# A change to a kernel

A Trainium2 kernel in Tile for eight cores. Each change is traced through the code before it is run; then its result is given, and at the end why.

## The inputs

From the reference program:

~~~python
D_MODEL = 1024
BATCH = 1
SEQ = 256
DEPTH = 2
N_MIXERS = 2
N_POOL_LAYERS = (DEPTH + 1) // 2
N_DN_LAYERS = DEPTH // 2
RMS_EPS = 1e-6
POOL_WINDOWS = (2, 4, 8, 16)
POOL_GROUPS = len(POOL_WINDOWS)
POOL_GROUP_DIM = D_MODEL // POOL_GROUPS
DN_HEAD_DIM = 128
DN_HEADS = D_MODEL // DN_HEAD_DIM
DN_KEY_DIM = DN_HEADS * DN_HEAD_DIM
DN_CONV = 4
DN_CHUNK = 64
DN_IN_DIM = 4 * DN_KEY_DIM + 2 * DN_HEADS
DENSE_FF = 2816
N_EXPERTS = 8
TOP_K = 2
EXPERT_FF = 3584
kernel_name = "hybrid_pool_gdn_moe_trunk"
_drawn_inputs = setup_float32
def setup_float32(seed: int = 0) -> dict:
    key = jax.random.key(0)
    ks = jax.random.split(key, 24)
    f32 = jnp.float32
    D = D_MODEL
    NP, ND = N_POOL_LAYERS, N_DN_LAYERS
    def nrm(k, shape, fan_in):
        return jax.random.normal(k, shape, f32) * (fan_in ** -0.5)
    def gain(k, shape):
        return 1.0 + 0.05 * jax.random.normal(k, shape, f32)
    dt = jnp.exp(jax.random.uniform(ks[10], (ND, DN_HEADS), f32,
                                    minval=math.log(1e-3), maxval=math.log(1e-1)))
    return {
        "x": jax.random.normal(ks[0], (BATCH, SEQ, D), f32),
        "norm_mix_g": gain(ks[1], (DEPTH, D)),
        "norm_ffn_g": gain(ks[2], (DEPTH, D)),
        "pool_w_in": nrm(ks[3], (NP, D, D), D),
        "pool_w_group": nrm(ks[4], (NP, POOL_GROUPS, POOL_GROUP_DIM, POOL_GROUP_DIM), POOL_GROUP_DIM),
        "pool_scale": gain(ks[5], (NP, D)),
        "dn_w_in": nrm(ks[6], (ND, D, DN_IN_DIM), D),
        "dn_conv_w": nrm(ks[7], (ND, DN_CONV, 3 * DN_KEY_DIM), DN_CONV),
        "dn_a_log": jnp.log(jax.random.uniform(ks[8], (ND, DN_HEADS), f32, minval=1.0, maxval=16.0)),
        "dn_dt_bias": dt + jnp.log(-jnp.expm1(-dt)),
        "dn_norm_g": gain(ks[9], (ND, DN_HEAD_DIM)),
        "dn_w_out": nrm(ks[11], (ND, DN_KEY_DIM, D), DN_KEY_DIM),
        "ffn_w_gate": nrm(ks[12], (NP, D, DENSE_FF), D),
        "ffn_w_up": nrm(ks[13], (NP, D, DENSE_FF), D),
        "ffn_w_down": nrm(ks[14], (NP, DENSE_FF, D), DENSE_FF),
        "moe_router_w": nrm(ks[15], (ND, D, N_EXPERTS), D),
        "moe_router_b": 0.01 * jax.random.normal(ks[16], (ND, N_EXPERTS), f32),
        "moe_w_gate": nrm(ks[17], (ND, N_EXPERTS, D, EXPERT_FF), D),
        "moe_w_up": nrm(ks[18], (ND, N_EXPERTS, D, EXPERT_FF), D),
        "moe_w_down": nrm(ks[19], (ND, N_EXPERTS, EXPERT_FF, D), EXPERT_FF),
        "final_norm_g": gain(ks[20], (D,)),
    }
def setup_float32(seed=0):
    import zlib
    import numpy as np
    out = dict(_drawn_inputs(seed))
    spreads = {}
    factors = {'moe_router_b': 2.815}
    for name, (base, spread) in spreads.items():
        noise = np.random.default_rng([zlib.crc32(name.encode()), seed]).standard_normal(out[name].shape)
        drawn = base * np.exp(spread * noise) if base else spread * noise
        out[name] = __import__('jax').numpy.asarray(drawn.astype(out[name].dtype))
    for name, factor in factors.items():
        out[name] = (out[name] * factor).astype(out[name].dtype)
    return out
def setup_inputs():
    return {k: jnp.asarray(v).astype(jnp.bfloat16) for k, v in setup_float32(0).items()}
~~~

## The kernel

This version passes the check below. Parts that the changes do not touch are left out, as marked.

~~~python
import numpy as np
import ml_dtypes
import concourse.bass as bass
from concourse import mybir
ALL = ("core_a", "core_b", "hbm")
F32 = mybir.dt.float32
BF = mybir.dt.bfloat16
I32 = mybir.dt.int32
OP = mybir.AluOpType
AF = mybir.ActivationFunctionType
GROUPS = [list(range(8))]
EPS = 1e-6
CAP = 96
def input_shard_spec():
    return {
        "pool_w_in": (None, None, ("core_a", "core_b")),
        "pool_w_group": (None, ("core_a", "core_b"), None, "hbm"),
        "pool_scale": (None, ALL),
        "dn_a_log": (None, ALL),
        "dn_dt_bias": (None, ALL),
        "dn_w_out": (None, None, ALL),
        "ffn_w_gate": (None, None, ALL),
        "ffn_w_up": (None, None, ALL),
        "ffn_w_down": (None, ALL, None),
        "moe_w_gate": (None, ALL, None, None),
        "moe_w_up": (None, ALL, None, None),
        "moe_w_down": (None, ALL, None, None),
    }
def _tables():
    bf = ml_dtypes.bfloat16
    t = np.arange(256)
    band = np.zeros((8, 256, 256), np.float32)
    for c in range(8):
        w = (2, 4, 8, 16)[c // 2]
        for o in range(256):
            lo = max(0, o - w + 1)
            band[c, lo : o + 1, o] += 1.0 / min(o + 1, w)
        band[c, t, t] -= 1.0
    mlow = np.zeros((8, 8), np.float32)
    for c in range(8):
        mlow[c, :c] = 1
    return band.astype(bf), mlow
def kernel(tc, ins, outs):
    nc = tc.nc
    band_np, mlow_np = _tables()
    band_d = nc.inline_tensor(band_np, name="k_band")
    mlow_d = nc.inline_tensor(mlow_np, name="k_mlow")
    pid = nc.partition_id()
# ... lines 49 to 55 stand in the diff
        def __init__(self, eng):
            self.eng, self.held, self.last = eng, False, None
        def hold(self, on):
            self.held, self.last = on, None
        def __getattr__(self, name):
            f = getattr(self.eng, name)
            def call(*a, **kw):
                d = f(*a, **kw)
                if self.held:
                    if self.last is not None:
                        link(d, self.last, mybir.DependencyClass.NoSync, "order")
                    self.last = d
                return d
            return call
    V, S, T, G = (Pinned(e) for e in (nc.vector, nc.scalar, nc.tensor, nc.gpsimd))
    def link(d, dep, kind, why):
        tc.add_manual_dep(
            d.ins, dep.ins.name,
            mybir.DependencyInfo(kind, mybir.DependencyReason.DATA),
            reason=why,
        )
    since, tabled = [], [None]
    def act(*a, **kw):
        d = S.activation(*a, **kw)
        if tabled[0] is not None:
            link(d, tabled[0], mybir.DependencyClass.NoSync, "table")
        since.append(d)
        return d
    def table(name):
        p = S.preload_act_table_set(name)
        for d in since:
            link(p, d, mybir.DependencyClass.NoSync, "table")
        if tabled[0] is not None:
            link(p, tabled[0], mybir.DependencyClass.NoSync, "table")
        since.clear()
        tabled[0] = p
        return p
    def wload(out_, in_, dep=None):
        d = nc.sync.dma_start(out=out_, in_=in_)
        if dep is not None:
            link(d, dep, mybir.DependencyClass.Sync, "pace")
        if last_w[0] is not None:
# ... lines 98 to 100 left out
    ident = persist.tile([128, 128], BF, name="ident")
# ... lines 102 to 104 left out
    hT = [persist.tile([128, 8, 256], BF, name="hT%d" % i, tag="hT", bufs=2) for i in range(2)]
    hown = persist.tile([128, 256], F32, name="hown")
    ones_1 = persist.tile([128, 128], BF, name="ones_1")
# ... lines 108 to 115 left out
    def keep(t_, base, mult, pattern, fill, op=OP.is_ge):
        G.affine_select(out=t_, in_=t_, compare_op=op, fill=fill, base=base, pattern=pattern, channel_multiplier=mult)
    def upper(t_, strict, fill):
        keep(t_, -strict, -1, [[1, 128]], fill)
    def lower(t_, strict, fill):
        keep(t_, -strict, 1, [[-1, 128]], fill)
    def blocks(t_, n, fill):
        keep(t_, 0, 1, [[-n, 128 // n], [0, n]], fill)
        keep(t_, n - 1, -1, [[n, 128 // n], [0, n]], fill)
    G.memset(ident[:], 1.0)
    upper(ident[:], 0, 0.0)
    lower(ident[:], 0, 0.0)
    G.memset(epsc[:], EPS)
    G.memset(ones8[:], 1.0)
    early = tc.alloc_tile_pool(name="early", bufs=1, side="left")
    dn = tc.alloc_tile_pool(name="dn", bufs=1, side="right")
    rb = dn.tile([128, 256], F32, name="rb")
# ... lines 133 to 136 left out
    def warm(n, dep, w=128):
        p_ = ptile([128, 128])
        for _ in range(2 * n):
            d = T.matmul(p_[:, 0:w], ones_1[:], ones_1[:, 0:w], start=True, stop=True)
# ... lines 141 to 144 left out
    V.memset(ones_1[:], 1.0)
# ... lines 146 to 159 left out
    dwin = dn.tile([128, 8, 528], BF, name="dwin")
# ... lines 161 to 178 left out
    def gu_chunks(i, step=2):
        return [
            (t_[:, kk : kk + step], d_[:, kk : kk + step, 896 * i : 896 * i + 896])
            for kk in range(0, 8, step)
            for t_, d_ in ((gate_w[i], wg_d), (up_w[i], wu_d))
        ]
    def pump(n, dep):
        for _ in range(min(n, len(pending))):
            o_, i_ = pending.pop(0)
            wload(o_, i_, dep)
# ... lines 189 to 191 left out
    def mask(name, value, pool=dn):
        t_ = pool.tile([128, 128], BF, name=name)
        G.memset(t_[:], value)
        return t_
# ... lines 196 to 198 left out
    nlow = mask("nlow", 0.0)
    lower(nlow[:], 1, NEG)
# ... lines 201 to 203 left out
    nupi = mask("nupi", 0.0)
    upper(nupi[:], 0, NEG)
    bds = [mask("bd%d" % n, 1.0) for n in (16, 32, 64, 128)]
    for t_, n in zip(bds, (16, 32, 64)):
        blocks(t_[:], n, 0.0)
    offs = [dn.tile([128, 128], BF, name="off%d" % n) for n in (16, 32, 64)]
    for i in range(3):
        G.tensor_tensor(offs[i][:], bds[i + 1][:], bds[i][:], OP.subtract)
# ... lines 212 to 217 left out
    for t_ in sels:
        G.memset(t_[:], 0.0)
# ... lines 220 to 229 left out
    for e_ in (V, S, T):
        e_.hold(True)
    pg_ = ptile([128, 32], BF)
    px = [ptile([128, n, 256], BF) for n in (3, 3, 2)]
    def flip(tt):
        for k in range(8):
            T.transpose(px[k // 3][:, k % 3, tt * 128 : tt * 128 + 128], xs[:, tt, k * 128 : k * 128 + 128], ident[:])
    flip(0)
    T.transpose(pg_[:], grow[:], ident[0:32, 0:32])
    V.tensor_copy(gains[:], pg_[:])
    flip(1)
    for tt in range(2):
        act(junk[:], xs[:, tt, :], AF.Square, accum_out=ss0[:, tt : tt + 1])
    for k in range(8):
        if k > 5:
            act(xgT[:, k, :], px[k // 3][:, k % 3, :], AF.Copy, scale=mix_g0[:, k : k + 1])
        else:
            V.tensor_scalar(xgT[:, k, :], px[k // 3][:, k % 3, :], mix_g0[:, k : k + 1], None, OP.mult)
    act(r0[:], ss0[:], AF.Ln, scale=1.0 / 1024, bias=epsc[:])
    act(r0[:], r0[:], AF.Exp, scale=-0.5)
    pu = [ptile([128, 256]) for _ in range(2)]
    for tt in range(2):
# ... lines 252 to 254 left out
    for i, row in enumerate((16, 8, 24)):
# ... lines 256 to 259 left out
    ps = ptile([128, 256], BF)
    for tt in range(2):
        T.transpose(ps[:, tt * 128 : tt * 128 + 128], xo[:, tt, :], ident[:])
    V.tensor_scalar(u[:, 0, :], pu[0][:], r0[:, 0:1], None, OP.mult)
    act(u[:, 1, :], pu[1][:], AF.Copy, scale=r0[:, 1:2])
    act(xoT[:], ps[:], AF.Copy)
    xog = early.tile([128, 256], F32, name="xog")
    act(xog[:], ps[:], AF.Copy, scale=gown[:, 0:1])
    pm = [ptile([128, 256]) for _ in range(2)]
    for tt in range(2):
# ... lines 270 to 272 left out
    act(mT[:, 1, :], pm[1][:], AF.Copy)
    pp = ptile([128, 256])
    for j in range(2):
        mm = T.matmul(pp[:], pg[:, j, :], mT[:, j, :], start=j == 0, stop=j == 1)
    def send0(t_):
        V.scalar_tensor_tensor(t_[:], pp[:], scg[:], xog[:], OP.mult, OP.add)
        V.scalar_tensor_tensor(hown[:], pp[:], scf[:], xoT[:], OP.mult, OP.add)
    def gained(i):
        t_ = persist.tile([128, 256], F32, name="hgain%d" % i, tag="hgain")
        G.tensor_scalar(t_[:], hown[:], gown[:, i : i + 1], None, OP.mult)
        return t_
    def resend(ps, i, hg):
        def f(t_):
            V.scalar_tensor_tensor(t_[:], ps[:], gown[:, i : i + 1], hg[:], OP.mult, OP.add)
            V.tensor_tensor(hown[:], ps[:], hown[:], OP.add)
        return f
    for e_ in (V, S, T):
        e_.hold(False)
    warm(5, mm)
    def share(i, dst, send, nwarm=0):
        rows.append(persist.tile([8, 256], F32, name="rows%d" % i, tag="rows", bufs=2))
        rown = persist.tile([1, 256], F32, name="rown%d" % i, tag="rown")
        hsend = persist.tile([128, 256], BF, name="hsend%d" % i, tag="hsend")
        send(hsend)
        act(sqo[:], hown[:], AF.Square)
        p_ = ptile([1, 256])
        mm = T.matmul(p_[:], ones_1[:, 0:1], sqo[:], start=True, stop=True)
        if nwarm:
            warm(nwarm, mm)
        mark = act(rown[:], p_[:], AF.Copy)
        with tc.collective(replica_groups=GROUPS, shared_outs=[dst, rows[i][:]], sems=2) as cc:
            a = cc.remote_dma_broadcast_einops(dst, hsend[:], remote_sem=cc.sems[0], repeat="R p f -> S p R f")
            b = cc.remote_dma_broadcast_einops(rows[i][:], rown[:], remote_sem=cc.sems[1], repeat="R p f -> S (R p) f")
            cc.wait_inc(cc.sems[0], a, acquire=[dst])
            cc.wait_inc(cc.sems[1], b, acquire=[rows[i][:]])
        return mark
    def rms_row(i):
        p_ = ptile([128, 256])
        T.matmul(p_[:], ones8[:], rows[i][:], start=True, stop=True)
        act(lrow[:], p_[:], AF.Ln, scale=1.0 / 1024, bias=epsc[:])
        act(rb[:], lrow[:], AF.Exp, scale=-0.5)
    def rms_col(i, lc):
        p_ = ptile([128, 2])
        for tt in range(2):
            T.matmul(p_[:, tt : tt + 1], rows[i][:, tt * 128 : tt * 128 + 128], ones8[:, 0:1], start=True, stop=True)
        act(lc[:], p_[:], AF.Ln, scale=1.0 / 1024, bias=epsc[:])
        act(rc[:], lc[:], AF.Exp, scale=-0.5)
# ... lines 320 to 326 stand in the diff
    wload(fdown[:, 0:2, :], fd[0:256].rearrange("(p j) c -> p j c", j=2), mark)
    wload(dwin[:, :, 512:528], win[:, 4096:4112].rearrange("(k p) c -> p k c", p=128))
    wload(alog[:], ins["dn_a_log"].broadcast_to([128, 1]))
    wload(dtb[:], ins["dn_dt_bias"].broadcast_to([128, 1]))
    wload(crow[:], ins["dn_conv_w"][0].rearrange("j (s h c) -> (j s) h c", s=3, c=128)[:, bass.ds(pid, 1), :].rearrange("a o c -> a (o c)"))
    for s in (1, 2, 0, 3):
        wload(
            dwin[:, :, s * 128 : s * 128 + 128],
            win[:, s * 1024 : s * 1024 + 1024].rearrange("(k p) c -> p k c", p=128)[:, :, bass.ds(pid * 128, 128)],
        )
    pump(3, None)
    fact = early.tile([128, 3, 256], BF, name="fact")
    part = early.tile([128, 8, 256], BF, name="part")
    parts_in = early.tile([128, 8, 256], BF, name="parts_in")
    for e_ in (V, S, T):
        e_.hold(True)
    def ffn_in(m):
        n = min(128, 352 - 128 * m)
        ps = ptile([128, 2, 256])
        for i, w in enumerate((fgate, fup)):
            for k in range(8):
                T.matmul(ps[0:n, i, :], w[:, k, m:256:2] if m < 2 else w[:, k, 256:352], hT[0][:, k, :], start=k == 0, stop=k == 7)
        gu = early.tile([128, 2, 256], BF, name="gu", bufs=2)
        V.tensor_tensor(gu[0:n, 0], ps[0:n, 0], rb[0:n], OP.mult)
        V.tensor_tensor(gu[0:n, 1], ps[0:n, 1], rb[0:n], OP.mult)
        sg = early.tile([128, 256], BF, name="sg", bufs=2)
        act(sg[0:n], gu[0:n, 0, :], AF.Silu)
        return V.tensor_tensor(fact[0:n, m, :], sg[0:n], gu[0:n, 1, :], OP.mult)
    def ffn_out(m):
        n = min(128, 352 - 128 * m)
        for j in range(8):
            mm = T.matmul(pd[j // 2][:, j % 2, :], fdown[0:n, m, j * 128 : j * 128 + 128], fact[0:n, m, :], start=False, stop=m == 2 and j % 2 == 1)
            if m == 2 and j % 2:
                if j % 4 == 1:
                    V.tensor_copy(part[:, j - 1 : j + 1, :], pd[j // 2][:])
                else:
                    mark = act(part[:, j - 1 : j + 1, :], pd[j // 2][:], AF.Copy)
        return mm
    rms_row(0)
    table("silu_and_others")
    ffn_in(0)
    ffn_in(1)
# ... lines 369 to 372 left out
    mm = ffn_out(2)
    for e_ in (V, S, T):
        e_.hold(False)
    with tc.collective(replica_groups=GROUPS, shared_outs=[parts_in[:]], sems=1) as cc:
        inc = cc.remote_dma_broadcast_einops(parts_in[:], part[:], remote_sem=cc.sems[0], rearrange="R p S f -> S p R f")
        cc.wait_inc(cc.sems[0], inc, acquire=[parts_in[:]])
    warm(21, mm)
    mark = mm
# ... lines 381 to 386 left out
    ps = ptile([128, 256])
    for r in range(8):
        mm = T.matmul(ps[:], ident[:], parts_in[:, r, :], start=r == 0, stop=r == 7)
    warm(9, mm)
    send1 = resend(ps, 1, hg)
    mark = share(1, hT[1][:], send1, 11)
    early.release()
    latel = tc.alloc_tile_pool(name="latel", bufs=1, side="left", reuse_waits="tile")
# ... lines 395 to 397 left out
    def down_chunks(q, cuts=(0, 7, 14, 21, 28)):
        return [
            (down_w[q // 2][:, q % 2, a:b, :], wd_d[:, a:b, 256 * q : 256 * q + 256])
            for a, b in zip(cuts, cuts[1:])
# ... lines 402 to 404 left out
        link(d, mark, mybir.DependencyClass.NoSync, "idle")
        return d
    dwab = dn.tile([128, 8, 2], BF, name="dwab")
    idle(V.tensor_copy(dwab[:, :, 0], dwin[:, :, bass.ds(pid + 520, 1)].rearrange("p a o -> p (a o)")))
    idle(V.tensor_scalar(dwab[:, :, 1], dwin[:, :, bass.ds(pid + 512, 1)].rearrange("p a o -> p (a o)"), -1.0, None, OP.mult))
    expa = dn.tile([128, 2], F32, name="expa")
    idle(act(expa[:, 0:1], alog[:], AF.Exp))
    idle(V.tensor_scalar(expa[:, 1:2], expa[:, 0:1], -1.0, None, OP.mult))
    dtb2 = dn.tile([128, 2], F32, name="dtb2")
    G.memset(dtb2[:], 0.0)
    idle(V.tensor_copy(dtb2[:, 0:1], dtb[:]))
    cwf = dn.tile([128, 12], F32, name="cwf")
    ps = ptile([128, 12], BF)
    T.transpose(ps[:], crow[:], ident[0:12, 0:12])
    idle(V.tensor_copy(cwf[:], ps[:]))
    dg = dn.tile([128, 12, 128], BF, name="dg")
    for i in (1, 4, 7, 10):
        idle(V.tensor_scalar(dg[:, i, :], ident[:], cwf[:, i : i + 1], None, OP.mult))
    uneg = dn.tile([128, 128], F32, name="uneg")
    idle(V.tensor_scalar(uneg[:], uincl[:], expa[:, 1:2], None, OP.mult))
    aneg = dn.tile([128, 128], F32, name="aneg")
    idle(V.tensor_copy(aneg[:], expa[:, 1:2].broadcast_to([128, 128])))
    onesp = dn.tile([128, 2, 128], F32, name="onesp")
    G.memset(onesp[:, 0], 1.0)
    G.memset(onesp[:, 1], -1.0)
    spad = dn.tile([128, 3, 260], BF, name="spad")
    G.memset(spad[:], 0.0)
    epsq = dn.tile([128, 128], BF, name="epsq")
    G.memset(epsq[:], 128 * 128 * EPS)
    epso = dn.tile([128, 1], F32, name="epso")
    G.memset(epso[:], 128 * EPS * EPS)
    ngf = dn.tile([128, 1], F32, name="ngf")
    for i in (2, 5, 8, 11, 0, 3, 6, 9):
        idle(G.tensor_scalar(dg[:, i, :], ident[:], cwf[:, i : i + 1], None, OP.mult))
    pump(15, mark)
    h2 = hT[1]
    def flat(t):
        return t[:].rearrange("p a b -> p (a b)")
    def project(s):
        p_ = ptile([128, 256])
        for k in range(8):
            T.matmul(p_[:], dwin[:, k, s * 128 : s * 128 + 128], h2[:, k, :], start=k == 0, stop=k == 7)
        return p_
    def filler(n, w=128):
        for _ in range(n):
            T.matmul(wps[:, 0:w], ones_1[:], ones_1[:, 0:w], start=True, stop=True)
    def both(m):
        return m.unsqueeze(1).broadcast_to([128, 2, 128])
    def coeff(ones, rhs, m_):
        p_ = ptile([128, 2, 128])
        T.matmul(flat(p_), ones, flat(rhs), start=True, stop=False)
        for tt in range(2):
            T.matmul(p_[:, tt, :], ident[:], m_, start=False, stop=tt == 1)
        return p_
    def expo(name, p_, bias):
        e_ = dn.tile([128, 2, 128], BF, name=name)
        for tt in range(2):
            act(e_[:, tt, :], p_[:, tt, :], AF.Exp, bias=bias[:, tt : tt + 1])
        return e_
    def conv(s):
        p_ = ptile([128, 256])
        for j in range(4):
            T.matmul(p_[:], dg[:, j * 3 + s, :], spad[:, s, 1 + j : 257 + j], start=j == 0, stop=j == 3)
        return p_
    def sg_tile():
        return dn.tile([128, 256], F32, name="sge", tag="sge", bufs=2)
    def sg1(e_, src):
        act(e_[:], src, AF.Exp, scale=-1.0)
    def sg2(e_):
        act(e_[:], e_[:], AF.Ln, bias=1.0)
    def sg3(e_):
        act(e_[:], e_[:], AF.Exp, scale=-1.0)
    def dtile(name, w=128):
        return dn.tile([128, 2, w], BF, name=name)
    def evac(eng, dst, src):
        if eng is S:
            act(dst, src, AF.Copy)
        else:
            V.tensor_copy(dst, src)
    def evac2(eng, dst, src):
        for tt in range(2):
            evac(eng, dst[:, tt, :], src[:, tt, :])
    act3 = dn.tile([128, 3, 256], BF, name="act3")
    xab = dn.tile([128, 2, 2], F32, name="xab")
    nab = dn.tile([128, 2, 2], F32, name="nab")
    sp = dn.tile([128, 2, 2], F32, name="sp")
    nsb = dn.tile([128, 2], F32, name="nsb")
    a1 = dn.tile([128, 2, 128], F32, name="a1")
    a2 = dn.tile([128, 2, 128], F32, name="a2")
    gcs = dn.tile([128, 3], F32, name="gcs")
    ngc = dn.tile([128, 2], F32, name="ngc")
    alc = dn.tile([128, 2], F32, name="alc")
    sqk = dn.tile([128, 256], BF, name="sqk")
    sqq = dn.tile([128, 256], BF, name="sqq")
    krow = lrow
    kn = dn.tile([128, 256], BF, name="kn")
    beta = dn.tile([128, 2], F32, name="beta")
    kds = dn.tile([128, 1], F32, name="kds")
# ... lines 503 to 511 stand in the diff
    rms_col(1, lcol)
    pab = ptile([128, 2, 2])
    for tt in range(2):
        for k in range(8):
            T.matmul(pab[:, tt, :], h2[:, k, tt * 128 : tt * 128 + 128], dwab[:, k, :], start=k == 0, stop=k == 7)
    for tt in range(2):
        V.scalar_tensor_tensor(xab[:, tt, :], pab[:, tt, :], rc[:, tt : tt + 1], dtb2[:], OP.mult, OP.add)
    V.scalar_tensor_tensor(nab[:], xab[:], -1.0, xab[:], OP.mult, OP.min)
    pck = conv(1)
    ek = sg_tile()
    sg1(ek, pck[:])
    act(nab[:], nab[:], AF.Exp)
    sg2(ek)
    act(nab[:], nab[:], AF.Ln, bias=1.0)
# ... lines 526 to 555 stand in the diff
    for tt in range(2):
# ... lines 557 to 574 stand in the diff
        for tt in range(2):
            T.matmul(pa[:, tt, :], Nx[:, tt, :], Bx[:, tt, :], start=True, stop=True)
# ... lines 577 to 594 stand in the diff
        T.matmul(px[:, tt, :], ident[:], ident[:], start=True, stop=False)
        T.matmul(px[:, tt, :], ident[:], N1[:, tt, :], start=False, stop=False)
        T.matmul(px[:, tt, :], ident[:], N2[:, tt, :], start=False, stop=False)
        T.matmul(px[:, tt, :], B1[:, tt, :], N2[:, tt, :], start=False, stop=True)
    B4, N4, X1 = dtile("B4"), dtile("N4"), dtile("X1")
# ... lines 600 to 635 stand in the diff
    py = ptile([128, 384])
    for tt in range(2):
        T.matmul(pe[:, tt, :], ident[:], ident[:], start=True, stop=False)
        T.matmul(pe[:, tt, :], C3[0][:, tt, :], P16[:, tt, :], start=False, stop=True)
        T.matmul(ps32[:, tt, :], P16[:, tt, :], C3[1][:, tt, :], start=True, stop=True)
    for tt in range(2):
        T.matmul(ps64[:, tt, :], P16[:, tt, :], C3[2][:, tt, :], start=True, stop=True)
    for tt in range(2):
        T.matmul(rhs(py, tt), P16[:, tt, :], rhs(bb, tt), start=True, stop=True)
    E16, S32, S64 = dtile("E16"), dtile("S32"), dtile("S64")
    y16 = dn.tile([128, 384], BF, name="y16")
    evac2(V, E16, pe)
    evac2(S, S32, ps32)
    evac(V, S64[:], ps64[:])
# ... lines 650 to 656 stand in the diff
        T.matmul(pe[:, tt, :], ident[:], ident[:], start=True, stop=False)
        T.matmul(pe[:, tt, :], S32[:, tt, :], E16[:, tt, :], start=False, stop=True)
    for tt in range(2):
        T.matmul(ps64[:, tt, :], E16[:, tt, :], S64[:, tt, :], start=True, stop=True)
    for tt in range(2):
        T.matmul(rhs(py, tt), E16[:, tt, :], rhs(y16, tt), start=True, stop=True)
    E32, S64b = dtile("E32"), dtile("S64b")
    y32 = dn.tile([128, 384], BF, name="y32")
    evac2(V, E32, pe)
# ... lines 666 to 676 stand in the diff
        T.matmul(pe[:, tt, :], ident[:], ident[:], start=True, stop=False)
        T.matmul(pe[:, tt, :], S64b[:, tt, :], E32[:, tt, :], start=False, stop=True)
    for tt in range(2):
# ... lines 680 to 694 stand in the diff
    T.matmul(pw1[:], y64[:, 256:384], E64[:, 1, :], start=True, stop=True)
    pq = ptile([128, 2, 128])
# ... lines 697 to 740 stand in the diff
    with tc.collective(replica_groups=GROUPS, shared_outs=[oTs[:]], sems=2) as cc:
# ... lines 742 to 749 stand in the diff
            )
        for e_ in (V, S, T):
            e_.hold(False)
        for tt in range(2):
            cc.wait_inc(cc.sems[tt], incs[tt], acquire=[oTs[:, tt]])
    warm(14, mm)
    pump(1, mark)
    pi = ptile([128, 128])
    T.matmul(pi[:], ones_1[:], ustrict[:], start=True, stop=True)
    idle(V.tensor_copy(iota[:], pi[:]))
    idle(V.tensor_reduce(m16[:], ident[:].rearrange("p (b i) -> p i b", i=16), mybir.AxisListType.X, OP.add))
    idle(V.tensor_reduce(m32[:], ident[:].rearrange("p (b i) -> p i b", i=32), mybir.AxisListType.X, OP.add))
    for tt in range(2):
        idle(V.tensor_copy(sels[tt][:, tt::2], m16[:]))
    idle(V.tensor_copy(rw[:, :, 8:9], rw[:, :, bass.ds(pid, 1)]))
    idle(V.tensor_copy(rbf[:, 0:8], rbias[:]))
    idle(V.tensor_copy(rbf[:, 8:9], rbias[:, bass.ds(pid, 1)]))
    hg = gained(2)
    ps = ptile([128, 256])
    for tt in range(2):
        for k in range(8):
            mm = T.matmul(ps[:, tt * 128 : tt * 128 + 128], dwout[:, k, :], oTs[:, tt, k, :], start=k == 0, stop=k == 7)
    warm(7, mm)
    send2 = resend(ps, 2, hg)
    hT.append(persist.tile([128, 8, 256], BF, name="hT2", tag="hT", bufs=2))
    mark = share(2, hT[2][:], send2, 16)
    dn.release()
    later = tc.alloc_tile_pool(name="later", bufs=1, side="right", reuse_waits="tile")
    down_w.append(later.tile([128, 2, 28, 256], BF, name="dw1"))
    idsel = later.tile([128, 1024], BF, name="idsel")
    fg = later.tile([128, 256], BF, name="fg")
    hob = later.tile([128, 256], BF, name="hob")
    pump(99, mark)
    G.memset(idsel[:], 0.0)
    V.tensor_copy(idsel[:, bass.ds(pid * 128, 128)], ident[:])
    for q in range(4):
        wload(
            fg[32 * q : 32 * q + 32, :],
            ins["final_norm_g"].rearrange("(o c) -> o c", o=4)[q : q + 1, :].broadcast_to([32, 256]),
        )
    pending += down_chunks(2) + down_chunks(3, (0, 7, 14, 21, 26, 28))
    pump(99, None)
# ... lines 792 to 794 left out
    extra = persist.tile([128, 2, 1024], BF, name="extra", tag="hT", bufs=2)
# ... lines 796 to 798 left out
    for tt in range(2):
# ... lines 800 to 802 left out
    for tt in range(2):
        ps = ptile([128, 1024], BF)
        for k in range(8):
            mm = T.transpose(ps[:, k * 128 : k * 128 + 128], h3[:, k, tt * 128 : tt * 128 + 128], ident[:])
        act(hn[:, tt, :], ps[:], AF.Copy, scale=rc[:, tt : tt + 1])
# ... lines 808 to 813 left out
    for tt in range(2):
        V.scalar_tensor_tensor(L[:, tt, :], psl[:, tt, :], rc[:, tt : tt + 1], rbf[:], OP.mult, OP.add)
    for tt in range(2):
        V.scalar_tensor_tensor(eqm[:, tt, :], L[:, tt, 0:8], L[:, tt, 8:9], mlow[:], OP.is_equal, OP.mult)
        V.scalar_tensor_tensor(eqm[:, tt, :], L[:, tt, 0:8], L[:, tt, 8:9], eqm[:, tt, :], OP.is_gt, OP.add)
    V.tensor_reduce(rank[:], eqm[:], mybir.AxisListType.X, OP.add)
# ... lines 820 to 823 left out
    T.matmul(pspos[:, 1:2], ones_1[:], selb[:, 0:1], start=False, stop=True)
    T.matmul(pspos[:, 2:4], ones_1[:], selb[:], start=True, stop=True)
# ... lines 826 to 831 left out
    partA = persist.tile([128, 2, 768], BF, name="partA", tag="hT", bufs=2)
# ... lines 833 to 837 left out
        for tt in range(2):
            V.tensor_scalar(Pm[:, tt, :], iota[:, 0:CAP], pos_[:, tt : tt + 1], sel[:, tt : tt + 1], OP.is_equal, OP.mult)
    def gather():
        for half in range(2):
            px = ptile([128, 4, CAP])
            for k in range(4):
                for tt in range(2):
                    kk = 4 * half + k
                    g_ = T.matmul(px[:, k, :], hn[:, tt, kk * 128 : kk * 128 + 128], Pm[:, tt, :], start=tt == 0, stop=tt == 1)
            if half:
                act(X[:, 4:8, :], px[:], AF.Copy)
            else:
                V.tensor_copy(X[:, 0:4, :], px[:])
        return g_
    def gated():
        for tt in range(2):
            V.tensor_scalar(Pgm[:, tt, :], Pm[:, tt, :], gt[:, tt : tt + 1], None, OP.mult)
        pt = ptile([CAP, 256], BF)
        for tt in range(2):
            T.transpose(pt[:, tt * 128 : tt * 128 + 128], Pgm[:, tt, :], ident[:])
        V.tensor_copy(PgT[:], pt[:])
    def gate_up(lo=0, hi=28):
        for m in range(lo, hi, 2):
            pgu = ptile([128, 2, 2, CAP])
            for mm in range(2):
                i, c = (m + mm) // 7, ((m + mm) % 7) * 128
                for j, w in enumerate((gate_w, up_w)):
                    for k in range(8):
                        T.matmul(pgu[:, j, mm, :], w[i][:, k, c : c + 128], X[:, k, :], start=k == 0, stop=k == 7)
            sg = later.tile([128, 2, CAP], BF, name="sgm", bufs=2)
            act(sg[:], pgu[:, 0], AF.Silu)
            V.tensor_tensor(acts[:, m : m + 2, :], sg[:], pgu[:, 1], OP.mult)
    def down(q):
        pd = [ptile([128, CAP]) for _ in range(2)]
        for i in range(4):
            for j in range(2):
                for m in range(7 * i, 7 * i + 7):
                    T.matmul(pd[j][:], down_w[q // 2][:, q % 2, m, j * 128 : j * 128 + 128], acts[:, m, :], start=m == 0, stop=m == 27)
        yT = later.tile([128, 2, CAP], BF, name="yT", bufs=2)
        V.tensor_copy(yT[:, 0, :], pd[0][:])
        act(yT[:, 1, :], pd[1][:], AF.Copy)
        return yT
    def flipped(yT):
        pt = ptile([CAP, 256], BF)
        for j in range(2):
            T.transpose(pt[:, j * 128 : j * 128 + 128], yT[:, j, :], ident[:])
        ye = later.tile([CAP, 256], BF, name="ye", bufs=2)
        act(ye[:], pt[:], AF.Copy)
        return ye
    def seeded(q, more, main):
        c = slice(q * 256, q * 256 + 256)
        pp = [ptile([128, 256]) for _ in range(2)]
        for tt in range(2):
            if more:
                T.matmul(pp[tt][:], ident[:], extra[:, tt, c], start=True, stop=False)
# ... lines 893 to 895 left out
    def spread(ye, pp, dst, fresh):
        for tt in range(2):
            T.matmul(pp[tt][:], PgT[:, tt::2], ye[:], start=fresh, stop=True)
        V.tensor_copy(dst[:, 0, :], pp[0][:])
        act(dst[:, 1, :], pp[1][:], AF.Copy)
    def down_all(dsts, more, main):
# ... lines 902 to 907 left out
        pd = ptile([CAP, 256])
        for i in range(4):
            for m in range(7 * i, 7 * i + 7):
                T.matmul(pd[:], acts[:, m, :], down_w[1][:, 1, m, :], start=m == 0, stop=m == 27)
# ... lines 912 to 914 left out
        ye = later.tile([CAP, 256], BF, name="ye", bufs=2)
        V.tensor_copy(ye[:], pd[:])
        spread(ye, pp, dsts[3], fresh)
    choose(pos)
    V.tensor_tensor(cnt[:], pos[:, 2:3], pos[:, 3:4], OP.add)
# ... lines 920 to 922 left out
    for tt in range(2):
        V.max(mx[:, tt, :], L[:, tt, 0:8])
    V.tensor_tensor(xg[:], mx[:, :, 0], mx[:, :, 1], OP.add)
    V.scalar_tensor_tensor(xg[:], L[:, :, 8], 2.0, xg[:], OP.mult, OP.subtract)
    act(gt[:], xg[:], AF.Tanh, scale=0.5)
    V.tensor_scalar(gt[:], gt[:], 0.5, 0.5, OP.mult, OP.add)
    gated()
    count = nc.values_load(cnt[0:1, 0:1], min_val=0, max_val=256)
    G.memset(extra[:, 0, 0:1], 0.0)
    G.memset(partA[:, 0, 0:1], 0.0)
    G.memset(partB[:, 0, 0:1], 0.0)
    G.memset(acts[:, 0, 0:1], 0.0)
    parts = [partA[:, :, 0:256], partA[:, :, 256:512], partA[:, :, 512:768], partB[:]]
    with tc.If(count > CAP, preferred_fallthrough_block=False) as cmp:
        for over in range(1, -(-256 // CAP)):
            V.tensor_scalar(pos2[:], pos[:, 0:2], -float(CAP * over), None, OP.add)
# ... lines 939 to 956 left out
    with tc.collective(replica_groups=GROUPS, shared_outs=[recvA[:], recvB[:]], sems=2) as cc:
        pat = "R (S p) t f -> S (R p) t f"
# ... lines 959 to 964 left out
        for tt in range(2):
# ... lines 966 to 970 left out
    act(fj[:], pf[:], AF.Square, accum_out=fs[:])
# ... lines 972 to 975 left out
    act(fr[:], psr[:], AF.Ln, scale=1.0 / 1024, bias=epsc[:])
    act(fr[:], fr[:], AF.Exp, scale=-0.5)
    fin = later.tile([128, 256], BF, name="fin")
    fall = later.tile([128, 8, 256], BF, name="fall", tag="acts")
    with tc.collective(replica_groups=GROUPS, shared_outs=[fall[:]], sems=2) as cc:
        incs = []
        for h in range(2):
            p = slice(64 * h, 64 * h + 64)
            if h:
                act(fin[p], fpre[p], AF.Copy, scale=fr[p])
            else:
                V.tensor_scalar(fin[p], fpre[p], fr[p], None, OP.mult)
            incs.append(cc.remote_dma_broadcast_einops(fall[p], fin[p], remote_sem=cc.sems[h], repeat="R p f -> S p R f"))
# ... lines 989 to 997 left out
    psum.release()
    persist.release()
~~~

## The check

Each version is built for the chip and then run in the instruction-level simulator with its race detector on. The run must end, and the outputs must be finite and agree with the reference within bounds. A version can fail by a data race, a semaphore race, a deadlock, NaN or inf, wrong values, a read of memory that it has not written, or a refusal by the build. The simulator fills memory that was never written with NaN and refuses most reads of bytes that still belong to an earlier tile. Tile gives a tile its slot at its first write; tiles of one tag take their slots in the order in which the code first writes them, while other ready work may be reordered; a deadlock over slots is found when the kernel is built. The race detector takes semaphore waits and drains, with what follows from them, as order. Queue order serves between TensorE's matmuls and transposes, except in the row-tile case below; on another engine it does not order a compute instruction's write after an earlier compute instruction's read, whatever the distance. It also counts as data races, when nothing orders them, two engines on one PSUM bank and 32-partition quadrant, reads included; two matmuls from different row tiles of one tiling mode into one bank and quadrant; and two Pool instructions in which different Q7 cores both read or both write the same 16 partitions, the cores being counted from each operand's start partition. A wait on an engine's compute instruction covers its earlier compute instructions. Most reads of SBUF or PSUM bytes last written under another tensor's name are refused, padding included.

## Change 1, to the kernel above

~~~diff
--- before.py
+++ after.py
@@ -49,7 +49,7 @@
     x, out = ins["x"], outs[0]
     persist = tc.alloc_tile_pool(name="persist", bufs=1)
     psum = tc.alloc_tile_pool(name="psum", bufs=1, space=bass.MemoryType.PSUM)
-    def ptile(shape, dt=F32, tag="ps", bufs=7):
+    def ptile(shape, dt=F32, tag="ps", bufs=5):
         return psum.tile(shape, dt, tag=tag, bufs=bufs, name="ps")
     last_w = [None]
     class Pinned:
@@ -320,7 +320,7 @@
     zer = early.tile([128, 128], BF, name="zer")
     G.memset(zer[:], 0.0)
     mark = share(0, hT[0][:], send0, 10)
-    pd = [ptile([128, 2, 256]) for _ in range(4)]
+    pd = [ptile([128, 2, 256], tag=t_, bufs=1) for t_ in ("pj0", "pj1", "wps")] + [ptile([128, 2, 256])]
     for j in range(4):
         T.matmul(pd[j][:].rearrange("p a b -> p (a b)"), zer[:], pw[:, 0:2, :].rearrange("p a b -> p (a b)"), start=True, stop=False)
     win = ins["dn_w_in"][0]
@@ -503,9 +503,16 @@
     bg1 = dn.tile([128, 1], F32, name="bg1")
     kdec = dn.tile([128, 128], BF, name="kdec")
     bb = dn.tile([128, 384], BF, name="bb")
-    wps = psum.tile([128, 128], F32, tag="wps", bufs=1, name="wps")
+    wps = ptile([128, 128], tag="wps", bufs=1)
     for e_ in (V, S, T):
         e_.hold(True)
+    class Proj:
+        def __init__(self, s):
+            self.s, self.k, self.p = s, 0, ptile([128, 256], tag="pj%d" % (s == 3), bufs=1)
+        def go(self, n):
+            for _ in range(n):
+                T.matmul(self.p[:], dwin[:, self.k, self.s * 128 : self.s * 128 + 128], h2[:, self.k, :], start=self.k == 0, stop=self.k == 7)
+                self.k += 1
     rms_row(1)
     pk = project(1)
     V.tensor_tensor(spad[:, 1, 4:260], pk[:], rb[:], OP.mult)
@@ -526,30 +533,35 @@
     sg3(ek)
     V.scalar_tensor_tensor(sp[:], xab[:], 0.0, nab[:], OP.max, OP.add)
     V.tensor_scalar(nsb[:], sp[:, :, 1], -1.0, None, OP.mult)
+    act(beta[:], nsb[:], AF.Exp)
     for tt in range(2):
         V.tensor_scalar(a1[:, tt, :], uneg[:], sp[:, tt, 0:1], None, OP.mult)
+    for tt in range(2):
+        G.tensor_scalar(a2[:, tt, :], ident[:], nsb[:, tt : tt + 1], None, OP.mult)
+    for tt in range(2):
+        G.tensor_tensor(a2[:, tt, :], a2[:, tt, :], a1[:, tt, :], OP.add)
     pv = project(2)
-    filler(6)
+    prq = Proj(0)
+    prq.go(3)
     pgc = ptile([128, 4])
     T.matmul(pgc[:, 0:2], uneg[:], sp[:, :, 0], start=True, stop=True)
     T.matmul(pgc[:, 2:3], aneg[:], sp[:, 0, 0:1], start=True, stop=True)
+    pe_ = coeff(onesp[:, 1], a1, nlow[:])
+    V.tensor_tensor(act3[:, 1, :], ek[:], pck[:], OP.mult)
     V.tensor_copy(gcs[:], pgc[:, 0:3])
     V.tensor_scalar(ngc[:], pgc[:, 0:2], -1.0, None, OP.mult)
     V.tensor_tensor(alc[:], gcs[:, 0:2], nsb[:], OP.add)
-    pe_ = coeff(onesp[:, 1], a1, nlow[:])
-    V.tensor_tensor(act3[:, 1, :], ek[:], pck[:], OP.mult)
     V.tensor_tensor(sqk[:], act3[:, 1, :], act3[:, 1, :], OP.mult)
-    filler(6)
+    act(kds[:], ngc[:, 0:1], AF.Exp, bias=gcs[:, 2:3])
+    act(bg1[:], alc[:, 1:2], AF.Exp)
     pkn = ptile([128, 256])
     T.matmul(pkn[:], ones_1[:], sqk[:], start=True, stop=True)
-    filler(7)
-    for tt in range(2):
-        V.scalar_tensor_tensor(a2[:, tt, :], ident[:], nsb[:, tt : tt + 1], a1[:, tt, :], OP.mult, OP.add)
+    V.tensor_tensor(spad[:, 2, 4:260], pv[:], rb[:], OP.mult)
     act(krow[:], pkn[:], AF.Ln, bias=epsc[:])
     act(krow[:], krow[:], AF.Exp, scale=-0.5)
+    prq.go(2)
     pet = coeff(onesp[:, 0], a2, nupb[:])
     E = expo("E", pe_, alc)
-    V.tensor_tensor(spad[:, 2, 4:260], pv[:], rb[:], OP.mult)
     V.tensor_tensor(kn[:], act3[:, 1, :], krow[:], OP.mult)
     pcv = conv(2)
     psg = ptile([128, 2, 128])
@@ -557,18 +569,17 @@
         c = slice(tt * 128, tt * 128 + 128)
         T.matmul(psg[:, tt, :], kn[:, c], kn[:, c], start=True, stop=True)
     ETb = expo("ETb", pet, ngc)
-    ev = sg_tile()
-    sg1(ev, pcv[:])
     Eb = dtile("Eb")
     V.tensor_tensor(Eb[:], E[:], both(bds[0][:]), OP.mult)
     B1, N1, M = dtile("B1"), dtile("N1"), dtile("M")
     for tt in range(2):
         V.scalar_tensor_tensor(B1[:, tt, :], psg[:, tt, :], -1.0, Eb[:, tt, :], OP.mult, OP.mult)
         V.scalar_tensor_tensor(N1[:, tt, :], psg[:, tt, :], -1.0, ETb[:, tt, :], OP.mult, OP.mult)
-    V.scalar_tensor_tensor(M[:], psg[:], -1.0, E[:], OP.mult, OP.mult)
-    C3 = [dtile("C%d" % n) for n in (16, 32, 64)]
-    for t_, o_ in zip(C3, offs):
-        G.tensor_tensor(t_[:], M[:], both(o_[:]), OP.mult)
+    ev = sg_tile()
+    sg1(ev, pcv[:])
+    sg2(ev)
+    pqd = coeff(onesp[:, 0], a1, nupi[:])
+    prq.go(3)
     def square(Bx, Nx, both=True):
         pa = ptile([128, 2, 128])
         pb = ptile([128, 2, 128]) if both else None
@@ -577,18 +588,15 @@
             if both:
                 T.matmul(pb[:, tt, :], Bx[:, tt, :], Nx[:, tt, :], start=True, stop=True)
         return pa, pb
-    filler(10)
     pa, pb = square(B1, N1)
+    pgr = ptile([128, 128])
+    T.matmul(pgr[:], onesp[:, 0], a1[:, 1, :], start=True, stop=True)
+    filler(4)
     B2, N2 = dtile("B2"), dtile("N2")
     evac2(S, B2, pa)
     evac2(V, N2, pb)
-    sg2(ev)
     sg3(ev)
-    pq_ = ptile([128, 256])
-    def qpart(lo, hi):
-        for k in range(lo, hi):
-            T.matmul(pq_[:], dwin[:, k, 0:128], h2[:, k, :], start=k == 0, stop=k == 7)
-    qpart(0, 4)
+    V.tensor_tensor(spad[:, 0, 4:260], prq.p[:], rb[:], OP.mult)
     pa, pb = square(B2, N2)
     px = ptile([128, 2, 128])
     for tt in range(2):
@@ -600,36 +608,43 @@
     evac2(S, B4, pa)
     evac2(V, N4, pb)
     evac2(V, X1, px)
-    V.tensor_tensor(act3[:, 2, :], ev[:], pcv[:], OP.mult)
-    act(beta[:], nsb[:], AF.Exp)
-    act(kds[:], ngc[:, 0:1], AF.Exp, bias=gcs[:, 2:3])
-    act(bg1[:], alc[:, 1:2], AF.Exp)
-    qpart(4, 8)
+    egr = dn.tile([128, 128], F32, name="egr")
+    act(egr[:], pgr[:], AF.Exp)
+    V.scalar_tensor_tensor(M[:], psg[:], -1.0, E[:], OP.mult, OP.mult)
+    C3 = [dtile("C%d" % n) for n in (16, 32, 64)]
+    for t_, o_ in zip(C3, offs):
+        G.tensor_tensor(t_[:], M[:], both(o_[:]), OP.mult)
+    prz = Proj(3)
+    prz.go(2)
     pa, _ = square(B4, N4, False)
     px = ptile([128, 2, 128])
     for tt in range(2):
         T.matmul(px[:, tt, :], ident[:], X1[:, tt, :], start=True, stop=False)
         T.matmul(px[:, tt, :], B4[:, tt, :], X1[:, tt, :], start=False, stop=True)
+    pcq = conv(0)
     B8, X2 = dtile("B8"), dtile("X2")
     evac2(S, B8, pa)
     evac2(V, X2, px)
-    V.tensor_tensor(spad[:, 0, 4:260], pq_[:], rb[:], OP.mult)
-    ptk = ptile([128, 4, 128], BF)
-    for tt in range(2):
-        T.transpose(ptk[:, tt, :], kn[:, tt * 128 : tt * 128 + 128], ident[:])
-    for tt in range(2):
-        T.transpose(ptk[:, 2 + tt, :], act3[:, 2, tt * 128 : tt * 128 + 128], ident[:])
-    act(bb[:, 256:384], ptk[:, 1, :], AF.Copy, scale=bg1[:])
+    V.tensor_tensor(act3[:, 2, :], ev[:], pcv[:], OP.mult)
+    QD = dn.tile([128, 2, 128], BF, name="QD")
+    act(QD[:, 0, :], pqd[:, 0, :], AF.Exp, bias=ngc[:, 0:1])
     px = ptile([128, 2, 128])
     for tt in range(2):
         T.matmul(px[:, tt, :], ident[:], X2[:, tt, :], start=True, stop=False)
         T.matmul(px[:, tt, :], B8[:, tt, :], X2[:, tt, :], start=False, stop=True)
+    ptk = ptile([128, 4, 128], BF)
+    for tt in range(2):
+        T.transpose(ptk[:, tt, :], kn[:, tt * 128 : tt * 128 + 128], ident[:])
+    for tt in range(2):
+        T.transpose(ptk[:, 2 + tt, :], act3[:, 2, tt * 128 : tt * 128 + 128], ident[:])
     P16 = dtile("P16")
-    evac2(V, P16, px)
-    for tt in range(2):
-        act(bb[:, tt * 128 : tt * 128 + 128], ptk[:, 2 + tt, :], AF.Copy, scale=beta[:, tt : tt + 1])
-    V.tensor_scalar(kdec[:], ptk[:, 0, :], kds[:], None, OP.mult)
-    pcq = conv(0)
+    evac(V, P16[:, 0, :], px[:, 0, :])
+    evac(S, P16[:, 1, :], px[:, 1, :])
+    act(QD[:, 1, :], pqd[:, 1, :], AF.Exp, bias=ngc[:, 1:2])
+    for tt in range(2):
+        V.tensor_scalar(bb[:, tt * 128 : tt * 128 + 128], ptk[:, 2 + tt, :], beta[:, tt : tt + 1], None, OP.mult)
+    act(bb[:, 256:384], ptk[:, 1, :], AF.Copy, scale=bg1[:])
+    filler(4)
     def rhs(y, tt):
         return y[:, 0:128] if tt == 0 else y[:, 128:384]
     pe, ps32, ps64 = (ptile([128, 2, 128]) for _ in range(3))
@@ -650,7 +665,7 @@
     evac(S, y16[:], py[:])
     eq = sg_tile()
     sg1(eq, pcq[:])
-    pz = project(3)
+    prz.go(3)
     pe, ps64 = (ptile([128, 2, 128]) for _ in range(2))
     py = ptile([128, 384])
     for tt in range(2):
@@ -666,11 +681,8 @@
     evac2(S, S64b, ps64)
     evac(V, y32[:], py[:])
     sg2(eq)
-    sg3(eq)
-    zr = dn.tile([128, 256], F32, name="zr")
+    prz.go(3)
     V.tensor_copy(ngf[:], ng[:])
-    V.tensor_tensor(zr[:], pz[:], rb[:], OP.mult)
-    pqd = coeff(onesp[:, 0], a1, nupi[:])
     pe = ptile([128, 2, 128])
     py = ptile([128, 384])
     for tt in range(2):
@@ -680,15 +692,16 @@
         T.matmul(rhs(py, tt), E32[:, tt, :], rhs(y32, tt), start=True, stop=True)
     E64 = dtile("E64")
     y64 = dn.tile([128, 384], BF, name="y64")
+    sg3(eq)
+    zr = dn.tile([128, 256], F32, name="zr")
     evac2(V, E64, pe)
     evac(S, y64[:], py[:])
     V.tensor_tensor(act3[:, 0, :], eq[:], pcq[:], OP.mult)
     G.tensor_tensor(sqq[:], act3[:, 0, :], act3[:, 0, :], OP.mult)
+    V.tensor_tensor(zr[:], prz.p[:], rb[:], OP.mult)
     ez = sg_tile()
     sg1(ez, zr[:])
-    QD = expo("QD", pqd, ngc)
-    pgr = ptile([128, 128])
-    T.matmul(pgr[:], onesp[:, 0], a1[:, 1, :], start=True, stop=True)
+    filler(6)
     pv0 = ptile([128, 128])
     T.matmul(pv0[:], E64[:, 0, :], y64[:, 0:128], start=True, stop=True)
     pw1 = ptile([128, 128])
@@ -697,44 +710,48 @@
     for tt in range(2):
         c = slice(tt * 128, tt * 128 + 128)
         T.matmul(pq[:, tt, :], kn[:, c], act3[:, 0, c], start=True, stop=True)
+    filler(4)
+    V.tensor_scalar(kdec[:], ptk[:, 0, :], kds[:], None, OP.mult)
     vn0 = dn.tile([128, 128], BF, name="vn0")
     V.tensor_copy(vn0[:], pv0[:])
     w1 = dn.tile([128, 128], BF, name="w1")
     act(w1[:], pw1[:], AF.Copy, scale=-1.0)
-    egr = dn.tile([128, 128], F32, name="egr")
-    act(egr[:], pgr[:], AF.Exp)
     pst = ptile([128, 128])
     T.matmul(pst[:], kdec[:], vn0[:], start=True, stop=True)
     pv1 = ptile([128, 128])
     T.matmul(pv1[:], E64[:, 1, :], y64[:, 128:256], start=True, stop=False)
+    filler(3)
     qkd = dn.tile([128, 2, 128], BF, name="qkd")
     V.tensor_tensor(qkd[:, 0, :], pq[:, 0, :], QD[:, 0, :], OP.mult)
     st = dn.tile([128, 128], BF, name="st")
     V.tensor_copy(st[:], pst[:])
+    sg2(ez)
     qg = dn.tile([128, 128], BF, name="qg")
     V.tensor_tensor(qg[:], act3[:, 0, 128:256], egr[:], OP.mult)
-    sg2(ez)
-    sg3(ez)
     po = [ptile([128, 128]) for _ in range(2)]
     T.matmul(po[0][:], vn0[:], qkd[:, 0, :], start=True, stop=True)
     T.matmul(pv1[:], w1[:], st[:], start=False, stop=True)
     T.matmul(po[1][:], st[:], qg[:], start=True, stop=False)
+    filler(3)
     vn1 = dn.tile([128, 128], BF, name="vn1")
     V.tensor_tensor(qkd[:, 1, :], pq[:, 1, :], QD[:, 1, :], OP.mult)
     V.tensor_copy(vn1[:], pv1[:])
-    T.matmul(po[1][:], vn1[:], qkd[:, 1, :], start=False, stop=True)
-    zg = dn.tile([128, 256], F32, name="zg")
-    V.scalar_tensor_tensor(zg[:], zr[:], ngf[:], ez[:], OP.mult, OP.mult)
     oT = dn.tile([128, 2, 128], BF, name="oT")
     osq = dn.tile([128, 256], BF, name="osq")
     oz = dn.tile([128, 256], F32, name="oz")
     ro = lrow
-    pn = [ptile([128, 128]) for _ in range(2)]
+    pn = ptile([128, 2, 128])
     halves = [slice(0, 128), slice(128, 256)]
-    for tt, c in enumerate(halves):
-        act(osq[:, c], po[tt][:], AF.Square)
-        T.matmul(pn[tt][:], epsq[:], sqq[:, c], start=True, stop=False)
-        mm = T.matmul(pn[tt][:], ones_1[:], osq[:, c], start=False, stop=True)
+    act(osq[:, 0:128], po[0][:], AF.Square)
+    sg3(ez)
+    T.matmul(pn[:].rearrange("p a b -> p (a b)"), epsq[:], sqq[:], start=True, stop=False)
+    T.matmul(po[1][:], vn1[:], qkd[:, 1, :], start=False, stop=True)
+    T.matmul(pn[:, 0, :], ones_1[:], osq[:, 0:128], start=False, stop=False)
+    zg = dn.tile([128, 256], F32, name="zg")
+    V.scalar_tensor_tensor(zg[:], zr[:], ngf[:], ez[:], OP.mult, OP.mult)
+    act(osq[:, 128:256], po[1][:], AF.Square)
+    filler(3)
+    mm = T.matmul(pn[:, 1, :], ones_1[:], osq[:, 128:256], start=False, stop=True)
     for tt, c in enumerate(halves):
         V.tensor_tensor(oz[:, c], po[tt][:], zg[:, c], OP.mult)
     oTs = persist.tile([128, 2, 8, 128], BF, name="oTs", tag="hT", bufs=2)
@@ -742,8 +759,9 @@
         incs = []
         for tt in range(2):
             c = halves[tt]
-            act(ro[:, c], pn[tt][:], AF.Ln, scale=1.0 / 128, bias=epso[:])
-            act(ro[:, c], ro[:, c], AF.Exp, scale=-0.5)
+            if tt == 0:
+                act(ro[:], flat(pn), AF.Ln, scale=1.0 / 128, bias=epso[:])
+                act(ro[:], ro[:], AF.Exp, scale=-0.5)
             mark = V.tensor_tensor(oT[:, tt, :], oz[:, c], ro[:, c], OP.mult)
             incs.append(
                 cc.remote_dma_broadcast_einops(oTs[:, tt], oT[:, tt, :], remote_sem=cc.sems[tt], repeat="R p f -> S p R f")
~~~

### Trace

1. The diff in order.
   - `ptile` default: tag `ps` goes from 7 to 5 buffers.
   - `pd`: three tiles move to tags `pj0`, `pj1` and `wps` (one buffer each); the fourth stays in `ps`.
   - `wps` comes from `ptile`; class `Proj` accumulates a projection in `pj0` (s=0) or `pj1` (s=3).
   - Gate and key part: `beta`, `kds` and `bg1` move up. `a2` is built on Pool from `ident`, `nsb` and `a1`. `pe_`, the `spad` 2 write and the `prq` pieces move.
   - Solve part: `M`/`C3` move after the `X1` copy. `pqd` and `pgr` move before the second squaring. The `act3[:, 2]` product moves after `X2`.
   - Later part: `QD` is split in two, `P16` is copied by two engines, `kdec` moves down, and `prz` replaces `project(3)`.
   - Tail: `pn` becomes one [128, 2, 128] tile, and one Ln/Exp pair covers both halves.

2. PSUM size. Five `ps` banks plus `pj0`, `pj1` and `wps` make 8 banks, where 7 + 1 stood before. The largest tile, [128, 2, 256] fp32, is 2048 bytes, exactly one bank. The Trainium skill's PSUM page gives 8 banks of 2 KiB per partition, so the total fits.

3. Do the one-buffer tags lock up? `pd[0]` to `pd[2]` are last read in `ffn_out(2)` by `part[:, j - 1 : j + 1, :]`. `Proj(0)`, `Proj(3)` and `wps` are first written much later and nothing before them waits on them. `prq.go` runs 3+2+3 = 8 and `prz.go` runs 2+3+3 = 8, so k covers 0 to 7 with `start` at 0 and `stop` at 7. These close.

4. Do the new Pool operands hold up? `G.tensor_scalar(a2...)` reads `ident`, `nsb` and `a1`, all in SBUF, and writes SBUF. Its second instruction reads partitions that the same core wrote, in place, over 128 partitions from the same start. No PSUM operand appears, so the Pool rule is kept.

5. `ps` slots, gate part. The held engines V, S and T keep program order through `link(d, self.last, ...)`, from `hold(True)` after `wps` until the release inside the `oTs` collective. Up to `pv`, the live `ps` tiles are `pck` and `pv`. `pgc` makes 3 and `pe_` makes 4. The `act3[:, 1]` product frees `pck`, and `gcs`/`ngc` free `pgc`. `pkn` makes 3, then the `spad` 2 write frees `pv` and the Ln frees `pkn`. `pet` makes 2, and `E` frees `pe_`. Nothing here exceeds 5.

6. `ps` slots, entering the solve. `pcv = conv(2)` and `psg` join `pet`: 3. `ETb` frees `pet`: 2. `pqd = coeff(onesp[:, 0], a1, nupi[:])`: 3, namely `pcv`, `psg` and `pqd`. The last readers of these three are:
   - `pcv`: `V.tensor_tensor(act3[:, 2, :], ev[:], pcv[:], OP.mult)`, after `evac2(V, X2, px)`.
   - `psg`: `V.scalar_tensor_tensor(M[:], psg[:], ...)`, after `evac2(V, X1, px)`.
   - `pqd`: the two `act(QD[...])` lines, after `evac2(S, B8, pa)`.

7. First squaring. `square(B1, N1)` takes `pa` and `pb`: 5 of 5. Then `T.matmul(pgr[:], ...)` needs a sixth. Is that already a cycle? `evac2(S, B2, pa)` needs only the squaring matmuls, which precede `pgr` on T, and on S it follows `sg2(ev)`, which needs only `ev`. So S drains `pa`, a slot opens and `pgr` gets it. V drains `pb` likewise. This place is a stall and not a deadlock. Live afterwards are `pcv`, `psg`, `pqd` and `pgr`: 4. `pgr` is last read by `act(egr[:], pgr[:], AF.Exp)`, after `evac2(S, B4, pa)`.

8. Second squaring, `square(B2, N2)`. The loop over `tt` writes `pa[:, tt]` and then, under `if both`, `pb[:, tt]`. T order is therefore pa0, pb0, pa1, pb1, followed by the `px` matmuls. pa0 takes the fifth slot. pb0 is the first write of a sixth tile. Can any holder be released?
   - `pa` needs both halves copied by `evac2(S, B4, pa)`. Its second half needs pa1, which stands behind pb0 on T.
   - `pgr` is freed by `egr`, behind that second `B4` copy on S.
   - `pqd` is freed by `QD`, still later on S, behind `B8`.
   - `psg` is freed by `M`, behind `evac2(V, N4, pb)` and the `X1` copy on V, both of which read tiles not yet written.
   - `pcv` is freed by the `act3[:, 2]` product, later still on V.
   All five holders wait on something behind pb0, so the cycle closes.

9. Could reordering break the cycle? T, S and V are all held here, since the diff adds no `hold(False)` before the collective. `act` goes through `S.activation`, and `evac` on V uses `V.tensor_copy`, so both are linked. Moving pa1 ahead of pb0 would break the T chain. Hoisting `egr` or `M` would break the S or V chain. Reads of one `pa` half do not release the tile, because the release depends on all its accessors. Sharing a slot is no way out either. With 7 buffers the six tiles up to `pb` and the `px` after them would just fit; with 5 they do not.

10. Remaining places, briefly. `pn` opens its bank with one 256-column `start=True` matmul, and both later writes use `start=False`, which accumulates as the PSUM page of the Trainium skill describes for a group with `first_mm` on its first matmul. `P16` halves copied by V and S sit in one bank, as do other split reads; Tile serializes same-bank pairs of different engines within a tile. `kdec` still reads `ptk[:, 0, :]`, keeping `ptk` alive longer, which adds slot pressure after the point already stuck.

11. Weighing. Step 8 does not depend on timing: the number of slots and the pinned orders fix it, and a slot deadlock is found when the kernel is built, before any run. No earlier failure came out of the other steps. The forecast is a deadlock over the `ps` slots at the second squaring.

Verdict before the run: it deadlocks (chance of passing: 4 in 100).

### Result

The version deadlocked.

~~~text
concourse.bass_interp.DeadlockException: Deadlock detected!
Tile ps_863 (needed by I-865, InstMatmult from kernel.py::63) is waiting for a slot of tag 'ps' (without tag= or offset=, a tile's tag is its name) of pool 'psum' (bufs=5); all of that tag's slots are held by ps_812, ps_817, ps_835, ps_848, ps_862.
If the tiles on a line above must be live at the same time, raise bufs= for their tag or give some of them another tag.
Core 0, ins I-866, InstMatmult from kernel.py::63 deadlocked waiting for instruction I-865, InstMatmult from kernel.py::63 to start in instruction I-866
Core 0, ins I-867, InstMatmult from kernel.py::63 deadlocked waiting for instruction I-866, InstMatmult from kernel.py::63 to start in instruction I-867
~~~

## Trying a fix

Step 8 found it. The holders `ps_812`, `ps_817`, `ps_835`, `ps_848` and `ps_862` are `pcv`, `psg`, `pqd`, `pgr` and `pa`; `ps_863` is `pb`. The early `pgr` is one tile too many. It needs another bank, and `pj1` stays idle until `prz`.

~~~diff
--- before.py
+++ after.py
@@ -590,5 +590,5 @@
         return pa, pb
     pa, pb = square(B1, N1)
-    pgr = ptile([128, 128])
+    pgr = ptile([128, 128], tag="pj1", bufs=1)
     T.matmul(pgr[:], onesp[:, 0], a1[:, 1, :], start=True, stop=True)
     filler(4)
~~~

The second squaring then fills exactly five slots, and its `px` waits only for the `B4` or `N4` copies, whose matmuls precede it. `prz` waits for `egr`, which needs only earlier TensorE work. The third squaring with `pcq` reaches five; the later `py` waits only for the copies of finished tiles. The total stays at 8 banks. The unpinned expert part with five buffers, partly unprinted, and races hidden so far remain the risk. Chance of passing: 85 in 100.

The patched version passed the check.

The run confirms that, with `pgr` in `pj1`, both squarings and the rest of the program get their slots, the expert part named as a risk included; the patched version was not run on a chip. The patch cures the fault. It keeps the five buffers and the moved lines. It adds one wait: the first `prz` write now waits for `egr`. The printed code shows no second place to mend.

## Why change 1 failed

The deciding rule is Tile's slot rule, confirmed by the message: a tile holds its slot until all its accessors are done, and the pinned order in the code (`link(d, self.last, ...)`) lets nothing pass a blocked write.

The kernel before change 1 had 7 buffers. `psg` was last read, by `M`, before the squarings, and `pgr` and `pqd` were first written after them.

On a chip. The build stops while the instructions are being ordered, so no program exists and nothing reaches a chip.

The trace in hindsight. Steps 5 to 9 hold. Step 4 has one slip without effect: `G.tensor_scalar(a2...)` reads only `ident` and `nsb`, and it is the `G.tensor_tensor` after it that reads `a1`; all of them are in SBUF. Step 8 decided it, with step 9 closing the way out by reordering; steps 5 to 7 supply its count. The result settles that step 7's first squaring only stalls, since the blocked write belongs to the second. Step 9's remark that 7 buffers would just fit recounts to 4 + 3 = 7, not run. Step 10's later slot pressure was not reached in the failing version; the patched version keeps `ptk` alive just as long and passes. No deciding step rested on left-out lines.

To carry over. When a change lowers `bufs` of a tag, moves a tile's first write earlier or moves its last use later, list the live tiles at each multi-tile step. Check that some holder's last use does not depend on the blocked write. On a queue pinned to program order, everything behind the blocked write depends on it.
